# A change to a kernel

A Trainium2 kernel in raw Bass. Each change is traced through the code before it is run; then its result is given, and at the end why.

## The inputs

From the reference program:

~~~python
D_MODEL = 1024
BATCH = 1
SEQ = 256
DEPTH = 1
CHUNK = 64
Q_BLOCK = 2 * CHUNK
HEAD_DIM = 64
CONV_CH = 256
CONV_W = 3
SB_HEADS = 6
FOX_HEADS = 6
SB_DIM = SB_HEADS * HEAD_DIM
FOX_DIM = FOX_HEADS * HEAD_DIM
D_MIX = CONV_CH + SB_DIM + FOX_DIM
D_IN = 3 * CONV_CH + 3 * SB_DIM + 3 * FOX_DIM + FOX_HEADS
N_MOD = 6
N_EXPERTS = 32
TOP_K = 4
D_EXPERT = D_MODEL
SWIGLU_ALPHA = 1.702
SWIGLU_LIMIT = 7.0
EPS = 1e-6
DEPTH_2 = 2
MIX_WIDTH = D_MODEL
A_HEADS = 4
A_HEAD_DIM = MIX_WIDTH // 2 // A_HEADS
A_WIDTH = A_HEADS * A_HEAD_DIM
B_HEADS = 4
B_HEAD_DIM = MIX_WIDTH // 2 // B_HEADS
B_WIDTH = B_HEADS * B_HEAD_DIM
IN_AB = A_WIDTH + 2 * B_WIDTH
CONV_WIDTH = 31
POOL_WINDOWS = (2, 4, 8, 16)
C_GROUPS = len(POOL_WINDOWS)
C_GROUP_DIM = D_MODEL // C_GROUPS
D_FF = int(math.ceil((8 * D_MODEL / 3) / 256) * 256)
N_EVEN = (DEPTH_2 + 1) // 2
N_ODD = DEPTH_2 // 2
RMS_EPS = 1e-6
LN_EPS = 1e-5
_drawn_inputs = setup_inputs
def setup_inputs(seed=0):
    out = dict(first_inputs(seed))
    for name, value in second_inputs(seed + 1).items():
        if name != "x":
            out[name + "_2"] = value
    return out
def setup_inputs(seed=0):
    import zlib
    import numpy as np
    out = dict(_drawn_inputs(seed))
    spreads = {}
    factors = {'sb_q_g': 5.083,
     'sb_k_g': 5.719,
     'fox_q_g': 5.285,
     'fox_k_g': 4.293,
     'router_b': 2.956,
     'b_mlp1': 23.988,
     'b_mlp2': 30.008,
     'conv_b_2': 4.16,
     'conv_ln_b_2': 7.661}
    for name, (base, spread) in spreads.items():
        noise = np.random.default_rng([zlib.crc32(name.encode()), seed]).standard_normal(out[name].shape)
        drawn = base * np.exp(spread * noise) if base else spread * noise
        out[name] = __import__('jax').numpy.asarray(drawn.astype(out[name].dtype))
    for name, factor in factors.items():
        out[name] = (out[name] * factor).astype(out[name].dtype)
    return out
~~~

## The kernel

This version passes the check below. Parts that the changes do not touch are left out, as marked.

~~~python
from contextlib import ExitStack
import numpy as np
import concourse.bass as bass
from concourse import mybir
F32 = mybir.dt.float32
F32R = mybir.dt.float32r
I32 = mybir.dt.int32
ALU = mybir.AluOpType
ACT = mybir.ActivationFunctionType
AX = mybir.AxisListType.X
NRING = 14
UNIT = 2048
NEXP = 32
CAP = 64
NFF = 22
BIG = 1.0e30
C_IE, C_T1, C_T2, C_MS, C_CM, C_ONE, C_IOTA, C_END = 0, 384, 512, 640, 768, 1152, 1280, 1408
ROWS = ["norm1_g", "norm2_g", "out_norm_g", "mix0", "mix1", "ffn0", "ffn1", "pool_scale", "final"]
RID = {n: i for i, n in enumerate(ROWS)}
CB, CC, CU, SQ, SK, SV, FQ, FK, FV, FL = 0, 256, 512, 768, 1152, 1536, 1920, 2304, 2688, 3072
def constants():
    p = np.arange(128)[:, None]
# ... lines 23 to 34 left out
def dft_tables():
    def cs(n, scale):
        k = (np.arange(n)[:, None] * np.arange(n)[None, :]) % n
        a = 2.0 * np.pi * k / n
        return np.cos(a) * scale, np.sin(a) * scale
    c2, s2 = cs(256, 1.0 / 16.0)
    c1, s1 = cs(128, 128.0 ** -0.5)
# ... lines 42 to 61 left out
class Queue:
    def __init__(self, sem):
        self.sem, self.n, self.items, self.seen, self.open = sem, 0, [], {}, []
        self.loaded, self.depth = [], 0
    def op(self, fn, *after, sig=True):
        waits = []
        for sem, val in after:
            if self.seen.get(id(sem), 0) < val:
                waits.append((sem, val))
                self.seen[id(sem)] = val
        self.items.append(("op", waits, fn, sig))
        if sig:
            self.n += 1
        return (self.sem, self.n)
    def mark(self):
        if self.items[-1][0] == "op" and self.items[-1][2] is not None and not self.items[-1][3]:
            self.items[-1] = self.items[-1][:3] + (True,)
            self.n += 1
        return (self.sem, self.n)
    def last(self):
        return (self.sem, self.n)
    def begin(self, count_ap, limit, ready):
        self.op(None, ready, sig=False)
        self.open.append((self.items, self.n, dict(self.seen), count_ap, limit))
        self.items = []
    def end(self):
        body = self.items
        self.items, n0, self.seen, ap, limit = self.open.pop()
        self.items.append(("if", ap, limit, body, n0, self.n - n0))
    def loads(self, items):
        out = {}
        for it in items:
            if it[0] == "dma":
                out[id(it[3])] = (it[3], out.get(id(it[3]), (None, 0))[1] + 16)
            elif it[0] == "if":
                for key, (s, k) in self.loads(it[3]).items():
                    out[key] = (s, out.get(key, (None, 0))[1] + k)
        return out
    def play(self, eng, items=None):
        for it in self.items if items is None else items:
            if it[0] == "dma":
                eng.dma_start(it[1], it[2]).then_inc(it[3], 16)
            elif it[0] == "op":
                for sem, val in it[1]:
                    eng.wait_ge(sem, val)
                if it[2] is not None:
                    ins = it[2](eng)
                    if it[3]:
                        ins.then_inc(self.sem, 1)
            else:
                _, ap, limit, body, n0, n = it
                v = next((r for key, r in self.loaded if key is ap), None)
                if v is None:
                    v = eng.value_load(ap, min_val=0, max_val=256)
                    self.loaded = [(ap, v)] + (self.loaded[:1] if self.depth == 0 else self.loaded)
                self.depth += 1
                was = self.loaded
                with eng.If(v > limit):
                    self.play(eng, body)
                self.loaded = was
                self.depth -= 1
                with eng.Else():
                    if n:
                        eng.wait_ge(self.sem, n0)
                        eng.sem_inc(self.sem, n)
                    for s, k in self.loads(body).values():
                        eng.sem_inc(s, k)
def build(nc, I, out):
    with ExitStack() as ctx:
        def sem(name):
            return ctx.enter_context(nc.semaphore(name))
        AW = 24536
        at_ring = -(-nc.sbuf_base // 32) * 32
        ring = ctx.enter_context(nc.sbuf_tensor("ring", [128, NRING * UNIT], F32))
        A = ctx.enter_context(nc.sbuf_tensor("arena", [128, AW], F32))
        at_arena = at_ring + NRING * UNIT * 4
        def rounded(name, at, n):
            return nc.alloc_sbuf_tensor_at(name, [128, n], F32R, offset=at)[:, :]
        PS = ctx.enter_context(nc.psum_tensor("ps", [128, 8, 512], F32))
        P = Queue(sem("s_pe"))
        V = Queue(sem("s_dve"))
        S = Queue(sem("s_act"))
        top = [0]
        def al(n):
            o = top[0]
            top[0] += n
            assert top[0] <= AW, top[0]
            return o
        def v1(o, n, p0=0, p1=128):
            return A[p0:p1, o:o + n]
        def mm(o, l, r, start, stop, *after, sig=False, skip=False):
            return P.op(lambda e: e.matmul(o, l, r, start=start, stop=stop, skip_group_check=skip), *after, sig=sig)
        def tr(o, i, n, *after, sig=False):
            return P.op(lambda e: e.transpose(o, i, n), *after, sig=sig)
        def ts(o, i, s1, s2, op0, op1, *after):
            if op1 is None:
                return V.op(lambda e: e.tensor_scalar(o, i, s1, None, op0), *after)
            return V.op(lambda e: e.tensor_scalar(o, i, s1, s2, op0, op1), *after)
        def tt_(o, a, b, op, *after):
            return V.op(lambda e: e.tensor_tensor(o, a, b, op), *after)
        def stt(o, a, s, b, op0, op1, *after):
            return V.op(lambda e: e.scalar_tensor_tensor(out=o, in0=a, scalar=s, in1=b, op0=op0, op1=op1), *after)
        def vcopy(o, i, *after):
            return V.op(lambda e: e.tensor_copy(o, i), *after)
        def red(o, i, op, *after):
            return V.op(lambda e: e.tensor_reduce(o, i, AX, op), *after)
        def recip(o, i, *after):
            return V.op(lambda e: e.reciprocal(o, i), *after)
        def act(o, i, f, *after, **kw):
            return S.op(lambda e: e.activation(o, i, f, **kw), *after)
# ... lines 172 to 174 left out
        held = {}
        turn = {"slots": list(range(7)), "at": 0}
        guard = {}
        def item(src, view):
            n = len(stream)
            s = turn["slots"][turn["at"] % len(turn["slots"])]
            turn["at"] += 1
            before = held.setdefault(s, [])
            stream.append((view(ring[:, s * UNIT:(s + 1) * UNIT]), src, s, before[-1] if before else None,
                           guard.pop(s, None)))
            before.append(n)
            return view(ring[:, s * UNIT:(s + 1) * UNIT]), (s_slot[s], 16 * len(before)), n
        def release(n, t=None):
            t = t or P.mark()
            for k in range(n):
                freed.setdefault(k, t)
        def release_these(units, t):
            for u in units:
                freed[u[2]] = t
        def rows_item(w, r0, nk, c0, ncol):
            src = w[r0:r0 + 128 * nk, c0:c0 + ncol].rearrange("(c p) n -> p c n", p=128)
            return item(src, lambda u: u[:, 0:nk * ncol].rearrange("p (c n) -> p c n", c=nk))
        lots = {"n": 0, "used": [None] * 4, "bufs": []}
        def split(src, shape, tk, t_free):
            q = lots["n"] % len(lots["bufs"])
            lots["n"] += 1
            hi, lo = (w.rearrange(*shape[0], **shape[1]) for w in lots["bufs"][q])
            w = [*([lots["used"][q]] if lots["used"][q] else []), *t_free]
            t = act(hi, src, ACT.Copy, tk, *w)
            t = tt_(lo, src, hi.bitcast(F32), ALU.subtract, t, tk, *w)
            return hi, lo, t, q
        def used(q):
            lots["used"][q] = P.mark()
        def mm3(o, lh, ll, rh, rl, first, last, *after, sig=False):
            mm(o, lh, rh, first, False, *after)
            mm(o, lh, rl, False, False)
            return mm(o, ll, rh, False, last, sig=sig)
        def pieces(plan, ahead=3, first=2):
            ready = []
            def upto(n):
                while len(ready) < min(n, len(plan)):
                    src, shape, tk, t_free, done = plan[len(ready)]
                    ready.append(split(src(), shape, tk(), t_free))
                    if done is not None:
                        release(done() + 1, ready[-1][2])
            def rest():
                for n in range(len(plan)):
                    upto(n + ahead + 1)
                    yield ready[n]
            upto(first)
            return rest()
        def add_units(plan, make, cut, shape, t_free):
            box = []
            def unit():
                if not box:
                    box.append(make())
                return box[0]
            for m in range(2):
                plan.append((lambda m=m: cut(unit()[0], m), shape, lambda: unit()[1], t_free,
                             (lambda: unit()[2]) if m else None))
        COLS = (("p (k n) -> p k n",), {"k": 8})
        FLAT = (("p n -> p n",), {})
        small = []
        def load(dst, src, *after):
            s = sem(f"s_l{len(small)}")
            small.append((dst, src, s, after))
            return (s, 16)
        o_c = al(C_END)
        CT = lambda a, n=128, p0=0, p1=128: v1(o_c + a, n, p0, p1)
        ident = CT(C_IE + 128)
        ones = CT(C_ONE)
        def sel(p0, k, r, m):
            return A[p0:p0 + k, o_c + C_IE + 128 + p0 + r:o_c + C_IE + 129 + p0 + r].to_broadcast([k, m])
        def shifted(s, prev):
            a = C_IE + (256 if prev else 128) - s
            return CT(a)
        o_x = al(2048)
        X = v1(o_x, 2048).rearrange("p (t d) -> p t d", t=2)
        o_rows = al(1024)
        NROW = len(ROWS)
        rows = v1(o_rows, 1024, 0, NROW)
        o_gc = al(8 * NROW)
        gcol = v1(o_gc, 8 * NROW).rearrange("p (k r) -> p k r", k=8)
        o_sm = al(400)
        sm_top = [o_sm]
        def sm(n, p0=0, p1=128):
            o = sm_top[0]
            sm_top[0] += n
            assert sm_top[0] <= o_sm + 400
            return v1(o, n, p0, p1)
        o_c8 = al(128)
        base = top[0]
        c8 = v1(o_c8, 128, 0, 8)
        t_c = load(c8, I["c"].rearrange("a (k p) -> (a k) p", p=128))
        t_const = load(v1(o_c, C_END), I["const"])
        t_x = load(X, I["x"].rearrange("a (t p) d -> p (a t) d", p=128))
        t_rows = [load(v1(o_rows, 1024, i, i + 1), a) for i, a in enumerate([
            I["norm1_g"][0:1, :], I["norm2_g"][0:1, :], I["out_norm_g"][0:1, :],
            I["norm_mix_g_2"][0:1, :], I["norm_mix_g_2"][1:2, :],
            I["norm_ffn_g_2"][0:1, :], I["norm_ffn_g_2"][1:2, :],
            I["pool_scale_2"][0:1, :], I["final_g_2"].rearrange("(a n) -> a n", a=1)])]
        o_P = al(6144)
        PJ = v1(o_P, 6144).rearrange("p (t n) -> p t n", t=2)
        o_hT = al(2304)
        hT = v1(o_hT, 2048).rearrange("p (k t) -> p k t", k=8)
        o_qk = al(3072)
        QKT = v1(o_qk, 3072).rearrange("p (c t) -> p c t", c=12)
        o_mr = al(1536)
        modr = v1(o_mr, 1536).rearrange("p (b n) -> p b n", b=3)
        o_ws = al(4608)
        WS = [v1(o_ws + 1152 * i, 1152).rearrange("p (h n) -> p h n", h=3) for i in range(4)]
        Y = v1(o_ws, 2048).rearrange("p (t n) -> p t n", t=2)
        T2k = v1(o_ws + 2048, 2048).rearrange("p (t n) -> p t n", t=2)
        o_cT = al(256)
        cTp = v1(o_cT, 256).rearrange("p (k m) -> p k m", k=8)
        o_wf = al(48)
        wf = v1(o_wf, 48).rearrange("p (k n) -> p k n", k=8)
# ... lines 292 to 298 left out
        for q in range(4):
            t_ab.append(load(modr[32 * q:32 * q + 1, :, :],
                             I["b_ada"].rearrange("a (b q n) -> a q b n", b=3, q=4)[:, q, :, :],
                             None))
        t_wf = load(wf, I["w_in"][0, :, FL:FL + 6].rearrange("(k p) n -> p k n", p=128))
        t_fb = load(fbrow, I["fox_f_b"])
        t_rb = load(rbrow, I["router_b"])
        t_cw = load(cwr, I["conv_w"][0, :, :])
        t_gq = []
        o_cwr = al(512)
        cwrow = v1(o_cwr, 512, 0, 31)
        vrow = v1(o_c8, 128, 32, 44)
        t_cwr = load(cwrow, I["conv_w_2"][0])
        t_vr = [load(v1(o_c8, 128, 32 + 4 * j, 36 + 4 * j), I[n][0].rearrange("(c p) -> c p", p=128))
                for j, n in enumerate(["conv_b_2", "conv_ln_g_2", "conv_ln_b_2"])]
        for i, n in enumerate(["sb_q_g", "sb_k_g", "fox_q_g", "fox_k_g"]):
            for hf in range(2):
                t_gq.append(load(A[64 * hf:64 * hf + 64, o_small1 + 8 + i:o_small1 + 9 + i],
                                 I[n].rearrange("a d -> d a")))
        t_z0 = V.op(lambda e: e.memset(v1(o_mr, 1536), 0.0))
        t_z1 = V.op(lambda e: e.memset(v1(o_cT, 256), 0.0))
        for i, (d, s, q, a) in enumerate(small):
            if a == (None,):
                small[i] = (d, s, q, (t_z0,))
        sc = sm(128, 0, 8)
        t = act(sc, c8, ACT.Sigmoid, t_c)
        t = tt_(sc, sc, c8, ALU.mult, t)
        t = tr(PS[:, 0, 0:8], sc, CT(C_IE + 128, 8, 0, 8), t, t_const, sig=True)
        t_cT = vcopy(cTp[:, :, 0], PS[:, 0, 0:8], t, t_z1)
        rs = sm(8)
        def rms_rows(dst, sq, *after, by=None):
            ss, rr = [rs[:, i:i + 1] for i in range(2)], [rs[:, 2 + i:3 + i] for i in range(2)]
            t = [act(sq[:, i, :], X[:, i, :], ACT.Square, *(by[i] if by else ()), *after, accum_out=ss[i])
                 for i in range(2)]
            for i in range(2):
                t[i] = ts(rr[i], ss[i], 1.0 / 1024, 1e-6, ALU.mult, ALU.add, t[i])
                t[i] = act(rr[i], rr[i], ACT.Sqrt, t[i])
            for i in range(2):
                t[i] = recip(rr[i], rr[i], t[i])
                if dst is not None:
                    t[i] = ts(dst[:, i, :], X[:, i, :], rr[i], None, ALU.mult, None, t[i])
            return t
        def to_T(src, dst, banks, t_src, t_bank, scale=None, bias=None, t_sb=()):
            toks = []
            for m in range(4):
                b = banks[m % len(banks)]
                for k in (2 * m, 2 * m + 1):
                    for i in range(2):
                        w = [t_src] + t_bank
                        if m >= len(banks):
                            w.append(toks[m - len(banks)])
                        o = (k % 2) * 256 + i * 128
                        t = tr(PS[:, b, o:o + 128], src(i, k), ident, *w, sig=(k % 2 == 1 and i == 1))
                for k in ((2 * m,) if scale is None else (2 * m, 2 * m + 1)):
                    o = (k % 2) * 256
                    if scale is None:
                        po = dst[:, k:k + 2, :]
                        pin = PS[:, b, :].rearrange("p (c n) -> p c n", c=2)
                        tk = act(po, pin, ACT.Copy, t) if m % 2 else vcopy(po, pin, t)
                        continue
                    pin, po = PS[:, b, o:o + 256], dst[:, k, :]
                    if bias is None:
                        s = scale(k)
                        if m % 2:
                            tk = act(po, pin, ACT.Copy, t, *t_sb, scale=s)
                        else:
                            tk = ts(po, pin, s, None, ALU.mult, None, t, *t_sb)
                    else:
                        s, b_ = scale(k), bias(k)
                        if m % 2:
                            tk = act(po, pin, ACT.Identity, t, *t_sb, scale=s, bias=b_)
                        else:
                            tk = ts(po, pin, s, b_, ALU.mult, ALU.add, t, *t_sb)
                toks.append(tk)
            return toks
        xn = Y
        t_xn = rms_rows(xn, T2k, t_x)[1]
        def ada_block(b, bank, t_bank):
            us = [rows_item(I["w_ada"][0], k * 128, 1, b * 2048, 2048) for k in range(8)]
            def step(k):
                u, tk, n = us[k]
                for q in range(4):
                    t = mm(PS[32 * q:32 * q + 32, bank, :], cTp[:, k, :], u[:, 0, q * 512:(q + 1) * 512],
                           k == 0, k == 7, tk, t_cT, *t_bank, sig=(q == 3))
                release(n + 1)
                return t
            def fin(t):
                return tt_(modr[:, b, :], PS[:, bank, :], modr[:, b, :], ALU.add, t, *t_ab)
            return step, fin
        step, fin = ada_block(0, 2, [])
        for k in range(8):
            t_ada = step(k)
        for k in range(8):
            t = tr(PS[:, 1, k * NROW:(k + 1) * NROW], A[0:NROW, o_rows + k * 128:o_rows + (k + 1) * 128],
                   CT(C_IE + 128, NROW, 0, NROW), *t_rows, sig=(k == 7))
        t_gcol = vcopy(gcol.rearrange("p k r -> p (k r)"), PS[:, 1, 0:8 * NROW], t)
        t_m0 = fin(t_ada)
        for cc in range(4):
            t = tr(PS[:, 3, cc * 128:(cc + 1) * 128], modr[:, 0, cc * 128:(cc + 1) * 128], ident, t_m0, sig=(cc == 3))
        mview = PS[:, 3, :].rearrange("p (c q z) -> p q c z", c=4, q=4)
        a1 = sm(8)
        s1 = sm(8)
        t_a1 = stt(a1.rearrange("p (q c) -> p q c", q=2), mview[:, 2:4, :, 0], 1.0,
                   gcol[:, :, RID["norm1_g"]].rearrange("p (q c) -> p q c", q=2), ALU.add, ALU.mult, t, t_gcol)
        t_s1 = vcopy(s1.rearrange("p (q c) -> p q c", q=2), mview[:, 0:2, :, 0], t)
        at_tail = at_ring + 7 * UNIT * 4
        hTH, hTL = (rounded(f"ht{n}", at_tail + 8192 * n, 2048).rearrange("p (k t) -> p k t", k=8) for n in range(2))
        lots["bufs"] = [tuple(rounded(f"wp{q}{n}", at_tail + 8192 * (2 + q) + 4096 * n, 1024) for n in range(2))
                        for q in range(4)]
        plan = []
        for j in range(3):
            for kk in range(4):
                add_units(plan, lambda j=j, kk=kk: rows_item(I["w_in"][0], kk * 256, 2, j * 1024, 1024),
                          lambda u, m: u[:, m, :], FLAT, [])
        in_stream = pieces(plan)
        t_hT = to_T(lambda i, k: xn[:, i, k * 128:(k + 1) * 128], hT, [4, 5, 6, 7], t_xn, [],
                    scale=lambda k: a1[:, k:k + 1], bias=lambda k: s1[:, k:k + 1], t_sb=[t_a1, t_s1])
        free = {b: [t_a1, t_s1, t_cT, t_gcol, *(t_hT if b > 3 else [])] for b in range(8)}
        t_hh = []
        for m in range(4):
            hc = hT[:, 2 * m:2 * m + 2, :]
            t = act(hTH[:, 2 * m:2 * m + 2, :], hc, ACT.Copy, t_hT[m])
            t_hh.append(tt_(hTL[:, 2 * m:2 * m + 2, :], hc, hTH[:, 2 * m:2 * m + 2, :].bitcast(F32), ALU.subtract, t,
                            t_hT[m]))
        ev = {}
        def project(j, bk):
            for k in range(8):
                hi, lo, tk, q = next(in_stream)
                for i in range(2):
                    for ns in range(2):
                        b = bk + 2 * i + ns
                        t = mm3(PS[:, b, :], hTH[:, k, i * 128:(i + 1) * 128], hTL[:, k, i * 128:(i + 1) * 128],
                                hi[:, ns * 512:(ns + 1) * 512], lo[:, ns * 512:(ns + 1) * 512], k == 0, k == 7,
                                tk, t_hh[k // 2], *free[b], sig=(k == 7))
                used(q)
            return t
        def land(j, bk, t):
            ev[j] = []
            for i in range(2):
                for ns in range(2):
                    b = bk + 2 * i + ns
                    d = PJ[:, i, j * 1024 + ns * 512:j * 1024 + (ns + 1) * 512]
                    ev[j].append(act(d, PS[:, b, :], ACT.Copy, t) if ns else vcopy(d, PS[:, b, :], t))
                    free[b] = ev[j][-1:]
        rq = v1(o_small1 + 16, 48)
        t_g8 = [ts(gq[i], gq[i], 0.125, None, ALU.mult, None, *t_gq) for i in (0, 2)]
        def head_norm(kind, c0, o_sq, *after):
            sqs = v1(o_sq, 1536).rearrange("p (t n) -> p t n", t=2)
            seg = PJ[:, :, c0:c0 + 768]
            t = act(sqs, seg, ACT.Square, *after)
            o_r = o_small1 + 16 + kind * 24
# ... lines 450 to 460 left out
        def head_turn(kind, c0, b0, t_n):
            for m in range(3):
                b = b0 + m
                for c in (2 * m, 2 * m + 1):
                    for i in range(2):
                        o = (c % 2) * 256 + i * 128
                        t = tr(PS[:, b, o:o + 128], PJ[:, i, c0 + c * 128:c0 + (c + 1) * 128], ident, t_n, *free[b],
                               sig=(c % 2 == 1 and i == 1))
                for c in (2 * m, 2 * m + 1):
                    g = gq[2 * kind + (c >= 3)]
                    d, o = QKT[:, kind * 6 + c, :], (c % 2) * 256
                    if m % 2:
                        tk = act(d, PS[:, b, o:o + 256], ACT.Copy, t, *t_g8, *t_gq, t_v, t_vw, scale=g)
                    else:
                        tk = ts(d, PS[:, b, o:o + 256], g, None, ALU.mult, None, t, *t_g8, *t_gq, t_v, t_vw)
                t_qk.setdefault(kind, []).append(tk)
# ... lines 477 to 479 left out
        for w in range(3):
            t = mm(PS[:, 4 + w // 2, (w % 2) * 256:(w % 2) * 256 + 256], sel(0, 3, w, 128), cwr, True, True, t_cw,
                   *free[4], sig=True)
            if w:
                t_cwb = vcopy(cwb[:, 512 * (w - 1):512 * (w - 1) + 512 // w], PS[:, 3 + w, 0:512 // w], t)
                free[3 + w] = [t_cwb]
        land(0, 0, t_p0)
        vcv = v1(o_ws, 512).rearrange("p (t n) -> p t n", t=2)
        vw = [v1(o_ws + 512 + 512 * i, 512).rearrange("p (t n) -> p t n", t=2) for i in range(3)]
        t_v = tt_(vcv, PJ[:, :, CC:CC + 256], PJ[:, :, CU:CU + 256], ALU.mult, *ev[0], *t_hT)
        for w in range(3):
            cb_ = cwb[:, w * 256:(w + 1) * 256].rearrange("p (o n) -> p o n", o=1).to_broadcast([128, 2, 256])
            t_vw = tt_(vw[w], vcv, cb_, ALU.mult, t_v, t_cwb)
        t = project(1, 4)
        land(1, 4, t)
        t_n0 = head_norm(0, SQ, o_ws + 2304, *ev[0], *ev[1], *t_hT)
        t = project(2, 0)
        turn["slots"], turn["at"] = [(turn["at"] + i) % 7 for i in range(7)] + list(range(7, NRING)), 0
        for n in range(7, NRING):
            guard[n] = P.last()
        for i in range(2):
            for k in range(8):
                mm(PS[:, 4, i * 8:i * 8 + 6], hT[:, k, i * 128:(i + 1) * 128], wf[:, k, :], k == 0, False, t_wf, *free[4])
            t_fl = mm(PS[:, 4, i * 8:i * 8 + 6], CT(C_ONE, 128, 0, 1), fbrow, False, True, t_fb, sig=True)
        land(2, 0, t)
        head_turn(0, SQ, 5, t_n0)
        t_n1 = head_norm(1, FQ, o_ws + 2304, *ev[1], *ev[2], t_n0)
        for i in range(2):
            o = PS[:, 0, i * 256:(i + 1) * 256]
            for w in range(3):
                last = w == 2
                t = mm(o, shifted(2 - w, False), vw[w][:, i, :], w == 0, last and i == 0, t_vw, *free[0])
            if i == 1:
                mm(o, shifted(2, True), vw[0][:, 0, :], False, False)
# ... lines 514 to 517 left out
        t = act(lg, fz, ACT.Abs, t_fl)
        t = act(lg, lg, ACT.Exp, t, scale=-1.0)
        t = act(lg, lg, ACT.Ln, t, bias=CT(C_ONE, 1))
        t_lf = stt(lf, fz, 0.0, lg, ALU.min, ALU.subtract, t)
        free[4] = [t_lf]
# ... lines 523 to 525 left out
        def ada_more(n):
            for _ in range(n):
                k = ada_at["n"]
                if k == 16:
                    return
                ada_at["n"] += 1
                if k == 8:
                    P.op(None, t_mod[0], sig=False)
                t = ada[k // 8][0](k % 8)
                if k % 8 == 7:
                    t_mod.append(ada[k // 8][1](t))
# ... lines 537 to 539 left out
        def running():
            mm(PS[:, 4, 16:22], CT(C_T1), lf[:, 0, :], True, True, t_lf)
            mm(PS[:, 4, 24:30], ones, lf[:, 0, :], True, False)
            t = mm(PS[:, 4, 24:30], CT(C_T1), lf[:, 1, :], False, True, sig=True)
            t_cum = vcopy(cum, PS[:, 4, 16:32].rearrange("p (t h) -> p t h", t=2)[:, :, 0:6], t)
            for i in range(2):
                t = tr(PS[0:6, 4, i * 128:(i + 1) * 128], cum[:, i, :], ident, t_cum, sig=(i == 1))
            t = ts(cumT, PS[0:6, 4, 0:256], -1.0, None, ALU.mult, None, t)
            P.op(None, t, sig=False)
            return t
        WC = [v1(o_hT + 1152 * i, 1152).rearrange("p (h n) -> p h n", h=3) for i in range(2)]
        MS2 = CT(C_MS).rearrange("p (a b n) -> p a b n", a=1, b=1).to_broadcast([128, 3, 2, 128])
        st = {}
        def diag(x):
            return x.rearrange("p h (b n) -> p h b n", b=3)[:, :, 0:3:2, :]
        def sb_z(g):
            for hh in range(3):
                h = 3 * g + hh
                c, o = h // 2, (h % 2) * 64
                kT, qT = QKT[o:o + 64, 3 + c, :], QKT[o:o + 64, c, :]
                mm(PS[:, 5 + hh, 0:256], kT[:, 0:128], qT, True, True, *free[5 + hh], *t_qk[0])
                t = mm(PS[:, 5 + hh, 256:384], kT[:, 128:256], qT[:, 128:256], True, True, sig=True)
            st["sz", g] = t
        def sb_a(g, L, LB, *after):
            Z = PS[:, 5:8, 0:384]
            t = act(L, Z, ACT.Abs, st["sz", g], *after)
            t = act(L, L, ACT.Exp, t, scale=-1.0)
            t = act(L, L, ACT.Ln, t, bias=CT(C_ONE, 1))
            t = stt(LB, Z, 0.0, L, ALU.min, ALU.subtract, t, *after)
            t = tt_(L, LB, Z, ALU.subtract, t)
            for b in (5, 6, 7):
                free[b] = [t]
            st["sa", g] = tt_(diag(L), diag(L), MS2, ALU.mult, t)
        def sb_r(g, L):
            for hh in range(3):
                b = 5 + hh
                mm(PS[:, b, 0:256], CT(C_T2), L[:, hh, 0:256], True, False, st["sa", g], *free[b])
                mm(PS[:, b, 128:256], ones, L[:, hh, 256:384], False, False)
                t = mm(PS[:, b, 256:384], CT(C_T2), L[:, hh, 256:384], False, True, sig=True)
            st["sr", g] = t
        def sb_b(g, L, LB):
            t = tt_(LB, LB, PS[:, 5:8, 0:384], ALU.add, st["sr", g])
            for b in (5, 6, 7):
                free[b] = [t]
            t = act(L, LB, ACT.Exp, t, st["sr", g])
            st["sb", g] = tt_(diag(L), diag(L), MS2, ALU.mult, t)
        def weigh(g, W, t_w, c_v):
            for hh in range(3):
                h = 3 * g + hh
                vv = [PJ[:, i, c_v + h * 64:c_v + (h + 1) * 64] for i in range(2)]
                oo = [PS[:, 0, i * 256 + hh * 64:i * 256 + (hh + 1) * 64] for i in range(2)]
                mm(oo[0], W[:, hh, 0:128], vv[0], True, True, t_w, *free[0])
                mm(oo[1], W[:, hh, 128:256], vv[0], True, False)
                t = mm(oo[1], W[:, hh, 256:384], vv[1], False, True, sig=True)
            return t
        def sb_o(g, L):
            t = weigh(g, L, st["sb", g], SV)
            t2 = vcopy(PJ[:, :, SQ + 192 * g:SQ + 192 * g + 192],
                       PS[:, 0, :].rearrange("p (t n) -> p t n", t=2)[:, :, 0:192], t)
            free[0] = [t2]
            st["so", g] = t2
        mxs = [v1(o_small1 + 64 + 16 * g, 6) for g in range(2)]
        sms = [v1(o_small1 + 72 + 16 * g, 6) for g in range(2)]
        def fx_z(g):
            for hh in range(3):
                h = 3 * g + hh
                b = 1 + hh
                c, o = h // 2, (h % 2) * 64
                kT, qT = QKT[o:o + 64, 9 + c, :], QKT[o:o + 64, 6 + c, :]
                mm(PS[:, b, 0:128], qT[:, 0:128], kT[:, 0:128], True, False, *free[b], *t_qk[1])
                mm(PS[:, b, 0:128], sel(0, 6, h, 128), cumT[:, 0:128], False, True, t_cumT)
                mm(PS[:, b, 128:384], qT[:, 128:256], kT, True, False)
                t = mm(PS[:, b, 128:384], sel(0, 6, h, 128), cumT[:, 0:256], False, True, sig=True)
            st["fz", g] = t
# ... lines 614 to 631 left out
        def fx_t(g, E):
            for hh in range(3):
                for q in range(3):
                    t = tr(PS[:, 1 + hh, q * 128:(q + 1) * 128], E[:, hh, q * 128:(q + 1) * 128], ident,
                           st["fe", g], *free[1 + hh], sig=(q == 2))
            st["ft", g] = t
        def fx_b(g, ET, *after):
            t = act(ET, PS[:, 1:4, 0:384], ACT.Copy, st["ft", g], *after)
            for b in (1, 2, 3):
                free[b] = [t]
            st["fb", g] = t
        def fx_o(g, ET):
            t = weigh(g, ET, st["fb", g], FV)
            for i in range(2):
                rb = sms[g][:, 3 * i:3 * i + 3].rearrange("p (h o) -> p h o", o=1).to_broadcast([128, 3, 64])
                t2 = tt_(PJ[:, i, FQ + 192 * g:FQ + 192 * g + 192].rearrange("p (h d) -> p h d", d=64),
                         PS[:, 0, i * 256:i * 256 + 192].rearrange("p (h d) -> p h d", d=64), rb, ALU.mult, t,
                         st["fr", g])
            free[0] = [t2]
            st["fo", g] = t2
# ... lines 652 to 656 left out
        free[0] = [t_yc0]
# ... lines 658 to 699 left out
        def spread(bank, k, p0, r, rhs, *after):
            return mm(PS[:, bank, :], sel(p0, k, r, 128), rhs, True, True, *after, sig=True)
        def mod_row(bank, v, half, *after):
            f = v * 1024 + half * 512
            b, q = f // 2048, (f % 2048) // 512
            return mm(PS[:, bank, :], sel_w(q), modr[:, b, :], True, True, *after, sig=True)
        def sel_w(q):
            return A[:, o_c + C_IE + 128 + 32 * q:o_c + C_IE + 129 + 32 * q].to_broadcast([128, 128])
# ... lines 708 to 711 left out
        TMP = v1(o_P + 3072, 1024)
# ... lines 713 to 724 left out
        plan = []
# ... lines 726 to 838 left out
        for _ in range(9):
# ... lines 840 to 872 left out
        def take(n):
            o = w_[0]
            w_[0] += n
            assert w_[0] <= w_[1]
            return v1(o, n)
        XG = take(512)
        GLU = take(512)
        SIG = take(512)
        LIN = [take(512), take(512)]
        OB = [take(512), take(512)]
        AT = [take(512), None]
        SG = take(256)
        ST = take(128)
        w_ = [o_qk, o_qk + 4608]
        XGT = [take(512) for _ in range(4)]
        SGT = [take(256) for _ in range(5)]
# ... lines 889 to 891 left out
        B = {k: list(t_moe0) for k in ("xg", "glu", "at0", "at1", "lin0", "lin1", "ob0", "ob1", "sg", "st")}
        xr = [list(t_moe0) for _ in range(4)]
        sr = [list(t_moe0) for _ in range(5)]
        HB = [(0, 1), (4, 5), (6, 7)]
        OBK = [3, 3]
        def hid(e, s):
            return 1 if s else 2 * (e % 2)
        acc_last = [[], []]
        def picks(e, c):
# ... lines 901 to 911 left out
            return t1, t2
        def gather_rows(t1):
            for i in range(2):
                for g in range(2):
                    t = mm(PS[64 * g:64 * g + 64, 3, :], ST[:, i * 64:(i + 1) * 64], H2[:, i, g * 512:(g + 1) * 512],
                           i == 0, i == 1, t1, *fb[3], sig=(i == 1 and g == 1))
            B["st"] = [t]
            t = act(XG, PS[:, 3, :], ACT.Copy, t, *B["xg"])
            fb[3] = [t]
            return t
        def gather_turn(k, t):
            for q in range(4):
                tq = tr(PS[:, 2, q * 128:(q + 1) * 128], XG[:, q * 128:(q + 1) * 128], ident, t, *fb[2], sig=(q == 3))
            B["xg"] = [tq]
            t = vcopy(XGT[k], PS[:, 2, :], tq, *xr[k])
            fb[2] = [t]
            return t
        def back_turn(k, t2):
            for i in range(2):
                tq = tr(PS[:, 2, i * 128:(i + 1) * 128], SG[:, i * 128:(i + 1) * 128], ident, t2, *fb[2], sig=(i == 1))
            B["sg"] = [tq]
            t = vcopy(SGT[k], PS[:, 2, 0:256], tq, *sr[k])
            fb[2] = [t]
            return t
        def mlp1_bias(e, s):
            for g in range(2):
                for ns in range(2):
                    f = (2 * g + ns) * 512
                    b = HB[hid(e, s)]
                    mm(PS[64 * g:64 * g + 64, b[ns], :], sel(0, 32, e, 64), B1[:, f:f + 512], True, False,
                       t_b1, *fb[b[0]])
# ... lines 943 to 955 left out
        def glu(t, s, hb):
            lin, key = LIN[s], f"lin{s}"
            b = HB[hb][0]
            U = PS[:, b:b + 2, :].rearrange("p b (n two) -> p b n two", two=2)
# ... lines 960 to 969 left out
        def mlp2_turn(s, t_a):
            for q in range(4):
                t = tr(PS[:, 2, q * 128:(q + 1) * 128], LIN[s][:, q * 128:(q + 1) * 128], ident, t_a, *fb[2],
                       sig=(q == 3))
            B[f"lin{s}"] = [t]
            t = act(AT[s], PS[:, 2, :], ACT.Copy, t, *B[f"at{s}"])
            fb[2] = [t]
            return t
        def mlp2(u2, s, t_at, units):
# ... lines 979 to 990 left out
            return t
        def back(i, k, s, t_o, t_s, b):
            for g in range(2):
                t = mm(PS[:, b + g, :], SGT[k][64 * g:64 * g + 64, i * 128:(i + 1) * 128],
                       OB[s][64 * g:64 * g + 64, :], True, True, t_o, t_s, *fb[b], sig=(g == 1))
            av = ACCv[:, i, :].rearrange("p (g n) -> p g n", g=2)
            ta = tt_(av, PS[:, b:b + 2, :], av, ALU.add, t, t_acc, *acc_last[i])
            acc_last[i] = [ta]
            fb[b] = [ta]
            B[f"ob{s}"] = [t]
            sr[k] = [t]
        engines = (P, V, S)
        def begin(ap, limit, who=engines):
            for q in who:
                q.begin(ap, limit, t_cnt)
        def end(who=engines):
            for q in who:
                q.end()
        def cnt_of(e, made={}):
            return made.setdefault(e, cnt[0:1, e:e + 1])
        p0 = picks(0, 0)
        t_x = gather_turn(0, gather_rows(p0[0]))
        t_s = back_turn(0, p0[1])
# ... lines 1014 to 1016 left out
        t_sb = back_turn(3, p0[1])
# ... lines 1018 to 1025 left out
        fb[4] = fb[6] = [t_acc]
        def w1_pieces(e, ks):
            return [rows_item(I["w_mlp1"][0, e], k * 128, 1, 0, 2048) for k in ks]
        pending = None
# ... lines 1030 to 1032 left out
        def second_start(e, u, k, t):
            P.mark()
            begin(cnt_of(e), CAP, (P,))
            mlp1_bias(e, 1)
            mlp1(u, k, 1, t, (0, 1))
            P.mark()
            end((P,))
            release_these(u, P.last())
# ... lines 1041 to 1102 left out
        Q = Queue(sem("s_sp"))
# ... lines 1104 to 1138 left out
        free = {b: [*t_back, t_x2, P.last(), V.last(), S.last()] for b in range(8)}
        top[0] = base
        o_n = al(2048)
        XN = v1(o_n, 2048).rearrange("p (t n) -> p t n", t=2)
        o_n2 = al(2048)
        XS = v1(o_n2, 2048).rearrange("p (t n) -> p t n", t=2)
        o_h = al(2048)
        HT = v1(o_h, 2048).rearrange("p (k t) -> p k t", k=8)
        o_f = al(4224)
        av = v1(o_f, 1024).rearrange("p (t n) -> p t n", t=2)
        UP = 15 + 256 + 15
        uT = v1(o_f + 1024, 4 * UP).rearrange("p (c n) -> p c n", c=4)
        SGm = v1(o_f + 2176, 1024).rearrange("p (c n) -> p c n", c=4)
        CV = v1(o_f + 3200, 1024).rearrange("p (c n) -> p c n", c=4)
        o_y = al(2048)
        YT = v1(o_y, 2048).rearrange("p (k t) -> p k t", k=8)
# ... lines 1155 to 1162 left out
        FTH = rounded("fth", at_s, NFF * 256).rearrange("p (k t) -> p k t", k=NFF)
        FTL = rounded("ftl", at_s + NFF * 1024, NFF * 256).rearrange("p (k t) -> p k t", k=NFF)
        HTH = rounded("hth", at_s + 2 * NFF * 1024, 2048).rearrange("p (k t) -> p k t", k=8)
# ... lines 1166 to 1168 left out
        HTL = rounded("htl", at_arena + 4 * o_r, 2048).rearrange("p (k t) -> p k t", k=8)
        CS = v1(o_r, 512)
        FH = v1(o_r + 512, 256)
        o_r += 2048
        WH, WL = [], []
# ... lines 1174 to 1183 left out
        free[7] = free[6] = [t_cw2]
        t_up = V.op(lambda e: e.memset(v1(o_f + 1024, 4 * UP), 0.0), *free[0])
        def gk(name):
            return lambda k: gcol[:, k, RID[name]:RID[name] + 1]
# ... lines 1188 to 1209 left out
        NPT = 9
        DG = ring[:, 7 * UNIT:7 * UNIT + NPT * 512].rearrange("p (c w n) -> p c w n", c=4, w=NPT)
# ... lines 1212 to 1217 left out
        plan = []
# ... lines 1219 to 1226 left out
        def diagonals():
            for c in range(4):
                for w in range(NPT):
                    yield act(DG[:, c, w, :], ident, ACT.Copy, t_cw2, t_x2, *free[0],
                              scale=cw2[:, c, 31 - NPT + w:32 - NPT + w])
# ... lines 1232 to 1259 left out
        def pe_taps(c):
            for w in range(NPT):
                at = 31 - NPT + w
                t = mm(PS[:, c // 2, (c % 2) * 256:(c % 2) * 256 + 256], DG[:, c, w, :], uT[:, c, at:at + 256],
                       w == 0, w == NPT - 1, t_dg, t_u, *free[c // 2], sig=(w == NPT - 1))
            return t
# ... lines 1266 to 1301 left out
        def some(gen, n=1):
            for _ in range(n):
                next(gen, None)
# ... lines 1305 to 1334 left out
        def out_ab(kk, *after):
            u, tk, n = rows_item(I["w_out_ab_2"][0], kk * 256, 2, 0, 1024)
            for c in range(2):
                k = 2 * kk + c
                for i in range(2):
                    for ns in range(2):
                        b = 4 + 2 * i + ns
                        t = mm(PS[:, b, :], YT[:, k, i * 128:(i + 1) * 128], u[:, c, ns * 512:(ns + 1) * 512],
                               k == 0, k == 7, tk, *after, *free[b], sig=(k == 7))
                        if k == 7:
                            done.append(t)
            release(n + 1)
# ... lines 1347 to 1367 left out
        def ffn(l, by, name, t_free):
# ... lines 1369 to 1380 left out
            SGF = XS.rearrange("p t n -> p (t n)")
            TA = XN.rearrange("p t n -> p (t n)")
            tf, ta = [], []
            for j in range(NFF // 2):
# ... lines 1385 to 1401 left out
                t2 = act(hi, tmp, ACT.Copy, t1, *t_free)
                t2 = tt_(lo, tmp, hi.bitcast(F32), ALU.subtract, t2, *t_free)
                ta.append(t2)
                tf.append(t2)
# ... lines 1406 to 1432 left out
        for k in range(8):
            g = k // 2
            b = k % 4
            for i in range(2):
                t1 = mm(PS[:, b, 0:256], XN[:, i, k * 128:(k + 1) * 128], pt[:, (g * 2 + i) * 256:(g * 2 + i + 1) * 256],
                        i == 0, i == 1, t, t_pt, *free[b], sig=(i == 1))
            sc_ = gk("mix1")(k)
            if k % 2:
                tk = act(HT[:, k, :], PS[:, b, 0:256], ACT.Copy, t1, scale=sc_)
            else:
                tk = ts(HT[:, k, :], PS[:, b, 0:256], sc_, None, ALU.mult, None, t1)
            free[b] = [tk]
            tp.append(tk)
        SC = v1(o_f, 2048)
        tsb = []
        for hf in range(2):
            t = spread(4 + hf, NROW, 0, RID["pool_scale"], A[0:NROW, o_rows + hf * 512:o_rows + hf * 512 + 512], *free[4])
            tsb.append(act(SC[:, hf * 512:(hf + 1) * 512], PS[:, 4 + hf, :], ACT.Copy, t, *t_x4[1]))
        for b in (4, 5):
            free[b] = list(tsb)
# ... lines 1453 to 1462 left out
        for i in range(2):
            for ns in range(2):
                b, tmp = 4 + 2 * i + ns, SC[:, 1024 + 512 * (ns % 2):1536 + 512 * (ns % 2)]
                t1 = tt_(tmp, PS[:, b, :], SC[:, ns * 512:(ns + 1) * 512], ALU.mult, mixed[b], *tsb, V.last())
                xs = X[:, i, ns * 512:(ns + 1) * 512]
                t_x5 = tt_(xs, xs, tmp, ALU.add, t1)
            by_x5.append([t_x5])
        for b in range(8):
            free[b] = [t_x5, *tp]
        t_x6 = ffn(1, by_x5, "ffn1", [t_x5])
        t = rms_rows(XN, XS, by=t_x6)[1]
        for hf in range(2):
            t1 = spread(hf, NROW, 0, RID["final"], A[0:NROW, o_rows + hf * 512:o_rows + hf * 512 + 512], *free[0])
            for i in range(2):
                xs = XN[:, i, hf * 512:(hf + 1) * 512]
                t_out = tt_(xs, xs, PS[:, hf, :], ALU.mult, t1, t)
        s_out = sem("s_out")
        block = ctx.enter_context(nc.Block())
        @block.sync
        def _(e):
            early = [x for x in small if not x[3] or x[3] == (t_z0,)]
            for n, (dst, src, s, before, other) in enumerate(stream):
                if n == n_post:
                    Q.play(e)
                for _ in range(2 if n in (0, 1) else 3):
                    if early:
                        d_, s_, q_, a_ = early.pop(0)
                        for q, v in a_:
                            e.wait_ge(q, v)
                        e.dma_start(d_, s_).then_inc(q_, 16)
                if before is not None:
                    e.wait_ge(*freed[before])
                if other is not None:
                    e.wait_ge(*other)
                e.dma_start(dst, src).then_inc(s_slot[s], 16)
            e.wait_ge(*t_out)
            e.dma_start(out.rearrange("a (t p) d -> p (a t) d", p=128), XN).then_inc(s_out, 16)
            e.wait_ge(s_out, 16)
        @block.gpsimd
        def _(e):
            for dst, src, s, after in small:
                if not after or after == (t_z0,):
                    continue
                for q, v in after:
                    e.wait_ge(q, v)
                e.dma_start(dst, src).then_inc(s, 16)
        @block.scalar
        def _(e):
            S.play(e)
        @block.vector
        def _(e):
            V.play(e)
        @block.tensor
        def _(e):
            P.play(e)
_INS = ["x", "c", "norm1_g", "w_ada", "b_ada", "w_in", "conv_w", "sb_q_g", "sb_k_g", "fox_q_g", "fox_k_g", "fox_f_b",
# ... lines 1519 to 1522 left out
def kernel(**inputs):
# ... lines 1524 to 1527 left out
    for name in _INS:
        a = np.ascontiguousarray(inputs[name])
        arrays[f"in_{name}"] = a
        aps[name] = nc.dram_tensor(f"in_{name}", a.shape, mybir.dt.from_np(a.dtype), kind="ExternalInput").ap()
    for name, a in (("const", constants()), ("dft", dft_tables()), ("pool", pool_tables())):
        arrays[f"in_{name}"] = a
        aps[name] = nc.dram_tensor(f"in_{name}", a.shape, mybir.dt.from_np(a.dtype), kind="ExternalInput").ap()
    out = nc.dram_tensor("out_0", (1, 256, 1024), F32, kind="ExternalOutput").ap()
# ... lines 1536 to 1539 left out
~~~

## The check

Each version is built for the chip and then run in the instruction-level simulator with its race detector on. The run must end, and the outputs must be finite and agree with the reference within bounds. A version can fail by a data race, a semaphore race, a deadlock, NaN or inf, wrong values, a read of memory that it has not written, or a refusal by the build. The simulator fills memory that was never written with NaN and refuses most reads of bytes that still belong to an earlier tile.

## Change 1, to the kernel above

~~~diff
--- before.py
+++ after.py
@@ -211,6 +211,7 @@
             return mm(o, ll, rh, False, last, sig=sig)
         def pieces(plan, ahead=3, first=2):
             ready = []
+            lots["ahead"] = ahead
             def upto(n):
                 while len(ready) < min(n, len(plan)):
                     src, shape, tk, t_free, done = plan[len(ready)]
@@ -219,7 +220,7 @@
                         release(done() + 1, ready[-1][2])
             def rest():
                 for n in range(len(plan)):
-                    upto(n + ahead + 1)
+                    upto(n + lots["ahead"] + 1)
                     yield ready[n]
             upto(first)
             return rest()
@@ -315,6 +316,9 @@
             for hf in range(2):
                 t_gq.append(load(A[64 * hf:64 * hf + 64, o_small1 + 8 + i:o_small1 + 9 + i],
                                  I[n].rearrange("a d -> d a")))
+        BM = ring[0:64, 7 * UNIT + 12288:7 * UNIT + 13312]
+        t_bm = [load(BM[32 * r:32 * r + 1, :], I["b_ada"][0:1, 1024 * r:1024 * r + 1024], None) for r in range(2)]
+        V.op(lambda e: e.memset(BM, 0.0))
         t_z0 = V.op(lambda e: e.memset(v1(o_mr, 1536), 0.0))
         t_z1 = V.op(lambda e: e.memset(v1(o_cT, 256), 0.0))
         for i, (d, s, q, a) in enumerate(small):
@@ -385,44 +389,77 @@
             def fin(t):
                 return tt_(modr[:, b, :], PS[:, bank, :], modr[:, b, :], ALU.add, t, *t_ab)
             return step, fin
-        step, fin = ada_block(0, 2, [])
         for k in range(8):
-            t_ada = step(k)
-        for k in range(8):
-            t = tr(PS[:, 1, k * NROW:(k + 1) * NROW], A[0:NROW, o_rows + k * 128:o_rows + (k + 1) * 128],
+            t = tr(PS[:, 7, k * NROW:(k + 1) * NROW], A[0:NROW, o_rows + k * 128:o_rows + (k + 1) * 128],
                    CT(C_IE + 128, NROW, 0, NROW), *t_rows, sig=(k == 7))
-        t_gcol = vcopy(gcol.rearrange("p k r -> p (k r)"), PS[:, 1, 0:8 * NROW], t)
-        t_m0 = fin(t_ada)
-        for cc in range(4):
-            t = tr(PS[:, 3, cc * 128:(cc + 1) * 128], modr[:, 0, cc * 128:(cc + 1) * 128], ident, t_m0, sig=(cc == 3))
-        mview = PS[:, 3, :].rearrange("p (c q z) -> p q c z", c=4, q=4)
+        t_gcol = vcopy(gcol.rearrange("p k r -> p (k r)"), PS[:, 7, 0:8 * NROW], t)
         a1 = sm(8)
         s1 = sm(8)
-        t_a1 = stt(a1.rearrange("p (q c) -> p q c", q=2), mview[:, 2:4, :, 0], 1.0,
-                   gcol[:, :, RID["norm1_g"]].rearrange("p (q c) -> p q c", q=2), ALU.add, ALU.mult, t, t_gcol)
-        t_s1 = vcopy(s1.rearrange("p (q c) -> p q c", q=2), mview[:, 0:2, :, 0], t)
         at_tail = at_ring + 7 * UNIT * 4
         hTH, hTL = (rounded(f"ht{n}", at_tail + 8192 * n, 2048).rearrange("p (k t) -> p k t", k=8) for n in range(2))
         lots["bufs"] = [tuple(rounded(f"wp{q}{n}", at_tail + 8192 * (2 + q) + 4096 * n, 1024) for n in range(2))
                         for q in range(4)]
+        ada_us, t_ada, t_hT, t_hh, st1 = {}, {}, [], [], {"acc": [], "turn": [t_gcol], 0: [], 1: []}
+        def ada_items(m):
+            ada_us[m] = [rows_item(I["w_ada"][0], 0, 8, 1024 * r + 256 * m, 256) for r in range(2)]
+        def ada_mm(m):
+            for k in range(8):
+                for r in range(2):
+                    u, tk, n = ada_us[m][r]
+                    t = mm(PS[32 * r:32 * r + 32, 6, 0:256], cTp[:, k, :], u[:, k, :], k == 0, k == 7, tk, t_cT,
+                           *st1["acc"], sig=(k == 7 and r == 1))
+            release_these(ada_us[m], t)
+            t_ada[m] = t
+        def h_chunk(m):
+            row = BM[:, 256 * m:256 * m + 256]
+            t = tt_(row, PS[0:64, 6, 0:256], row, ALU.add, t_ada[m], *t_bm)
+            st1["acc"] = [t]
+            for c in range(2):
+                t = tr(PS[:, 7, c * 64:(c + 1) * 64], row[:, c * 128:(c + 1) * 128], CT(C_IE + 128, 64, 0, 64), t,
+                       *st1["turn"], sig=(c == 1))
+            mv = PS[:, 7, 0:128].rearrange("p (c z) -> p c z", c=2)
+            ks = slice(2 * m, 2 * m + 2)
+            stt(a1[:, ks], mv[:, :, 32], 1.0, gcol[:, ks, RID["norm1_g"]], ALU.add, ALU.mult, t, t_gcol)
+            t_s = vcopy(s1[:, ks], mv[:, :, 0], t)
+            st1["turn"] = [t_s]
+            b = 4 + m % 2
+            for k in (2 * m, 2 * m + 1):
+                for i in range(2):
+                    o = (k % 2) * 256 + i * 128
+                    t = tr(PS[:, b, o:o + 128], xn[:, i, k * 128:(k + 1) * 128], ident, t_xn, *st1[m % 2],
+                           sig=(k % 2 == 1 and i == 1))
+            for k in (2 * m, 2 * m + 1):
+                o = (k % 2) * 256
+                t1 = act(hT[:, k, :], PS[:, b, o:o + 256], ACT.Identity, t, t_s, scale=a1[:, k:k + 1],
+                         bias=s1[:, k:k + 1])
+            st1[m % 2] = [t1]
+            t_hT.append(t1)
+            hc = hT[:, ks, :]
+            t = act(hTH[:, ks, :], hc, ACT.Copy, t1)
+            t_hh.append(tt_(hTL[:, ks, :], hc, hTH[:, ks, :].bitcast(F32), ALU.subtract, t, t1))
+        ada_items(0)
+        ada_items(1)
+        ada_mm(0)
+        h_chunk(0)
+        ada_mm(1)
         plan = []
         for j in range(3):
             for kk in range(4):
                 add_units(plan, lambda j=j, kk=kk: rows_item(I["w_in"][0], kk * 256, 2, j * 1024, 1024),
                           lambda u, m: u[:, m, :], FLAT, [])
-        in_stream = pieces(plan)
-        t_hT = to_T(lambda i, k: xn[:, i, k * 128:(k + 1) * 128], hT, [4, 5, 6, 7], t_xn, [],
-                    scale=lambda k: a1[:, k:k + 1], bias=lambda k: s1[:, k:k + 1], t_sb=[t_a1, t_s1])
-        free = {b: [t_a1, t_s1, t_cT, t_gcol, *(t_hT if b > 3 else [])] for b in range(8)}
-        t_hh = []
-        for m in range(4):
-            hc = hT[:, 2 * m:2 * m + 2, :]
-            t = act(hTH[:, 2 * m:2 * m + 2, :], hc, ACT.Copy, t_hT[m])
-            t_hh.append(tt_(hTL[:, 2 * m:2 * m + 2, :], hc, hTH[:, 2 * m:2 * m + 2, :].bitcast(F32), ALU.subtract, t,
-                            t_hT[m]))
+        in_stream = pieces(plan, 1)
+        free = {b: [t_gcol, t_cT] for b in range(8)}
         ev = {}
         def project(j, bk):
             for k in range(8):
+                if j == 0 and k % 2 == 0:
+                    m = k // 2
+                    if m < 2:
+                        ada_items(m + 2)
+                    if m < 3:
+                        h_chunk(m + 1)
+                if j == 1 and k == 0:
+                    lots["ahead"] = 3
                 hi, lo, tk, q = next(in_stream)
                 for i in range(2):
                     for ns in range(2):
@@ -431,6 +468,11 @@
                                 hi[:, ns * 512:(ns + 1) * 512], lo[:, ns * 512:(ns + 1) * 512], k == 0, k == 7,
                                 tk, t_hh[k // 2], *free[b], sig=(k == 7))
                 used(q)
+                if j == 0 and k % 2 and k < 4:
+                    ada_mm(k // 2 + 2)
+            if j == 0:
+                for b in range(4, 8):
+                    free[b] = [*t_hT, V.last()]
             return t
         def land(j, bk, t):
             ev[j] = []
@@ -1484,7 +1526,7 @@
             for n, (dst, src, s, before, other) in enumerate(stream):
                 if n == n_post:
                     Q.play(e)
-                for _ in range(2 if n in (0, 1) else 3):
+                for _ in range(2 if n in (0, 1) else 7):
                     if early:
                         d_, s_, q_, a_ = early.pop(0)
                         for q, v in a_:
~~~

### Trace

1. Hunks in order.
 - `pieces`: the look-ahead moves into `lots["ahead"]`.
 - New `BM`: ring partitions 0-63, columns 7*2048+12288 to +13312. It gets two loads `t_bm` and a V memset before `t_z0`.
 - The first ada block is replaced. The gcol transposes go to bank 7. `ada_items`/`ada_mm` put four 256-column chunks in bank 6, quadrants 0 and 1. `h_chunk` uses banks 6, 7 and 4 + m%2, and writes a1, s1, hT, hTH, hTL.
 - `pieces(plan, 1)`; `free` becomes `[t_gcol, t_cT]`.
 - `project`: chunks are interleaved when j = 0, and `free[4..7]` is reset at its end.
 - Sync: seven early loads per stream item instead of three.

2. Does BM overlap the overlays? hTH and hTL take 2*8192 bytes from `at_tail`, and the four buffer pairs take 4*8192. That totals 49152 bytes = 12288 floats. BM starts at 12288, ring column 26624, the start of slot 13, and ends at 27648 of 28672. It sits just after them, without overlap.

3. Who writes BM before its first read? `V.op(memset(BM))` comes before `t_z0`, so `t_z0` is a later V count. Both loads carry `(None,)`, and the loop that follows rewrites that to `(t_z0,)`. Sync waits for that count, then issues the DMAs. `h_chunk` waits `*t_bm`, each on its own semaphore at 16. The load is [1,1024] from b_ada columns 1024r, so row 0 is shift and row 32 is scale. Rows in between are zero.

4. Could a later DMA into slot 13 hit BM? `guard[n] = P.last()` is set after `project(2, 0)`. The last BM readers are the PE transposes of `h_chunk(3)`, in project 0, and BM's V writes precede those. Matmuls complete in program order, as the Trainium skill states for TensorE, so the guard covers them.

5. Early loads against deadlock. Printed small loads: 3 + 9 + 4 + 4 + 1 + 3 + 8 + 2 = 34; lines 292 to 298 are left out. Issue: n=0 two, n=1 two, then seven each: 18 after n=3, 39 after n=6. Items 0 to 6 use fresh slots and wait for nothing. The first slot wait, n=7, is on `ada_mm(0)`, which needs c, const and items 0 and 1, not BM. The loads proceed.

6. Stream by hand. n0,1 = ada 0; n2,3 = ada 1; n4 = first w_in unit (pieces 0 and 1); n5,6 = ada 2 at k=0; n7 = w_in at k=1, slot 0; n8,9 = ada 3 at k=2, slots 1 and 2; n10 at k=3, slot 3; n11 at k=5, slot 4; n12 at k=7, slot 5. n7 and n8 wait on `ada_mm(0)`; n9 and n10 on `ada_mm(1)`; n11 on the split of piece 1; n12 on `ada_mm(2)`, recorded at k=1. Each releaser is recorded before the waiting item and needs only lower-numbered items. No cycle appears.

7. Can a w_in release free an ada unit too soon? `release(done() + 1, ...)` does `setdefault` on every lower k, including n5 and n6 when n7's second half is split. `release_these` assigns `freed[u[2]] = t`, overriding an earlier entry and blocking a later setdefault. `freed` is read only when sync is played, at the end. The final values are the ada matmul tokens.

8. Look-ahead and the four split buffers. With ahead 1, yield n requests n+2 pieces. At j=1, k=0, n=8: `upto(12)` splits pieces 9 to 11; piece 11 uses buffer 3, last held by piece 7, whose `used(q)` has already run. Each split waits for `lots["used"][q]`. Later `pieces` calls reset the value themselves; those calls are in left-out lines, and the printed lines show in_stream exhausted after project 2, before later plans are formed.

9. Bank 6. `ada_mm(0)` is its first use. Two accumulation groups interleave over k, in partitions 0-31 and 32-63. The Trainium skill says the clearing at the start of a group covers the bank times the 32-partition quadrants written, so neither group clears the other. Only (k==7, r==1) signals, and PE order covers r=0. `h_chunk(m)` reads after `t_ada[m]`, then sets `acc`; the next `ada_mm` waits on it.

10. Bank 7. The gcol transposes are evacuated by `t_gcol`, which `turn` starts with. Each chunk writes columns 0-127 from row[64,128] with a 64x64 identity; stt and vcopy read z = 32 and z = 0; `turn = [t_s]` is the later V count. stt has one PSUM tensor, with gcol in SBUF. The old code took q 2:4 for scale and 0:2 for shift; r = 1 and r = 0 match that.

11. Banks 4 and 5. m=0 uses 4, m=1 uses 5, m=2 uses 4 again with `st1[0]`, the second ACT token of chunk 0. ACT is strict FIFO by the Trainium skill, so the first read is over as well. The activations wait `t_s`, a V count past the stt that writes a1.

12. Is each hTH/hTL chunk ready, and its token listed? k=0 indexes t_hh[0], from before the loop; k=2 index 1, appended at k=0; k=4 index 2, from k=2; k=6 index 3, from k=4. The last call is `h_chunk(3)` at k=4, after `ada_mm(3)` at k=3. No list index runs short.

13. Removed waits. `free[0..3]` loses t_a1, t_s1: those read bank 3 before, and do not now. Bank 0 held the c transpose, covered by t_cT. For banks 4 to 7 the end of project 0 puts `[*t_hT, V.last()]`, covering ACT reads of 4 and 5 and V reads of 6 and 7. The conv spread writes bank 5 under `free[4]`, but its first trip on PE already waited on that full list. `t_v` overwrites xn only after all of `t_hT`, hence after the PE transposes.

14. Is modr block 0 still needed? Its adder is gone. `mod_row` with v >= 2 reaches blocks 1 and 2, and `ada[k // 8]` supplies two blocks. The left-out lines could name block 0, `t_m0` or `t_a1`; no printed line after the change does.

15. Weighing. The riskiest new access is BM in slot 13: memset, DMA, V add, PE read, then reuse by the stream. It is closed by `(t_z0,)`, `*t_bm` and `guard[n] = P.last()`. Next is bank 6 turnover, closed by `*st1["acc"]`. No printed line leaves a fault open; the forecast is that the version passes, with left-out uses of removed names as the residual risk.

Verdict before the run: it passes the check (chance of passing: 85 in 100).

### Result

The version passed the check.

## Why change 1 passed

A near version deadlocked:

~~~text
DeadlockException: Deadlock detected!
simulate(): machine quiescent with 40 timeline(s) still parked — deadlock:
  core 0 I-11057: parked on SemWait { wait: SyncWait { sync_type: semaphore, id: 101, ant_name: Some("s_dve"), wait_mode: sem_ge_imm, wait_value: Some(13), wait_reg: None }, receive_overhead_ns: 29 }
  core 0 I-130: parked on SemWait { wait: SyncWait { sync_type: semaphore, id: 100, ant_name: Some("s_pe"), wait_mode: sem_ge_imm, wait_value: Some(6), wait_reg: None }, receive_overhead_ns: 0 }
[cut]
~~~

From that version to this one:

~~~diff
--- before.py
+++ after.py
@@ -1527,5 +1527,5 @@
                 if n == n_post:
                     Q.play(e)
-                for _ in range(2 if n in (0, 1) else 3):
+                for _ in range(2 if n in (0, 1) else 7):
                     if early:
                         d_, s_, q_, a_ = early.pop(0)
~~~

The riskiest place is the order on the sync queue. `h_chunk(0)` waits on `*t_bm`, whose two loads end the printed list of 34, at places 33 and 34. Its PE transposes wait for that V add, and `ada_mm(1)` comes behind them on PE. Item n=9 reuses slot 2 and waits on `freed[2]`, the token of `ada_mm(1)`. Sync therefore has to issue both BM loads before that wait.

With 3 loads per item, 2+2+8*3 = 28 have been issued when sync reaches the wait of n=9. BM is not among them, and the cycle closes.

The message fits. Counting printed signals, `s_dve` 13 is the add of `h_chunk(0)` (memset, z0, z1, sc, cT, six in `rms_rows`, gcol, add), and `s_pe` 6 is `ada_mm(1)` (c transpose, gcol, `ada_mm(0)`, row transpose, xn transposes, `ada_mm(1)`). I-11057 is likely the PE transpose and I-130 likely the sync wait; the message names no engine.

With `range(2 if n in (0, 1) else 7)`, up to 39 have been issued after n=6 and up to 60 before the wait of n=9. Lines 292 to 298, left out, could add loads ahead of BM. The rule comes from the code's queue order and the message.

On a chip. No chip run of this version is shown, and a pass in the simulator leaves that open.

The trace in hindsight. The forecast was right. Step 5 decided it, by counting 34 printed loads against 39 issued after n=6. It looked only at the first slot wait, n=7, which does not need BM. Its list of what `ada_mm(0)` needs is incomplete: the gcol transposes stand ahead of it on PE and wait on `*t_rows`, the nine row loads at places 4 to 12, which are all issued by n=3.

Step 6 is false: "needs only lower-numbered items". `ada_mm(1)`, the releaser for n9 and n10, follows `h_chunk(0)` on PE and so also needs the two BM loads. At 3 per item that dependence deadlocks. The numbering n0 to n12 recounts correctly.

Step 5 rested in part on left-out lines 292 to 298; steps 8 and 14 on later left-out uses. The pass settles those doubts for the simulator.

To carry over. When a change makes an early step need a small load issued from a queue that also waits on slot releases, count the loads issued before each such wait and follow the releaser through everything ahead of it on its engine.
